# A change to a kernel

A Trainium2 kernel in raw Bass. Each change is traced through the code before it is run; then its result is given, and at the end why.

## The inputs

From the reference program:

~~~python
D_MODEL = 1024
BATCH = 1
SEQ = 256
DEPTH = 2
N_MEM = 256
HEAD_DIM = 64
SWA_HEADS = 8
SWA_KV_HEADS = 2
SWA_GROUP = SWA_HEADS // SWA_KV_HEADS
WINDOW = 128
SB_HEADS = 8
SB_BLOCK = 128
HGRN_HEAD_DIM = 128
HGRN_HEADS = D_MODEL // HGRN_HEAD_DIM
HGRN_CHUNK = 32
XA_HEADS = 4
XA_HEAD_DIM = D_MODEL // XA_HEADS
D_FF = 128 * ((8 * D_MODEL // 3 + 127) // 128)
CONV_WIDTH = 3
ROPE_THETA = 10000.0
EPS = 1e-6
N_EVEN = (DEPTH + 1) // 2
N_ODD = DEPTH // 2
SWA_Q_W = SWA_HEADS * HEAD_DIM
SWA_KV_W = SWA_KV_HEADS * HEAD_DIM
SB_W = SB_HEADS * HEAD_DIM
AB_IN = SWA_Q_W + 2 * SWA_KV_W + 3 * SB_W
AB_OUT = SWA_Q_W + SB_W
N_MIXERS = 2
POOL_WINDOWS = (2, 4, 8, 16)
POOL_GROUPS = len(POOL_WINDOWS)
POOL_GROUP_DIM = D_MODEL // POOL_GROUPS
N_HEADS = 16
N_KV_GROUPS = 4
HEADS_PER_GROUP = N_HEADS // N_KV_GROUPS
HEAD_DIM_2 = D_MODEL // N_HEADS
Q_DIM = N_HEADS * HEAD_DIM_2
KV_DIM = N_KV_GROUPS * HEAD_DIM_2
N_BRANCHES = 3
CMP_STRIDE = 16
CMP_BLOCK = 2 * CMP_STRIDE
def setup_inputs(seed=0):
    out = dict(first_inputs(seed))
    for name, value in second_inputs(seed + 1).items():
        if name != "x":
            out[name + "_2"] = value
    return out
def setup_inputs(seed=0):
    import zlib
    import numpy as np
    out = dict(_drawn_inputs(seed))
    spreads = {}
    factors = {'norm_cross': 8.0,
     'norm_mem': 5.31,
     'swa_q_norm': 5.954,
     'swa_k_norm': 7.579,
     'hgrn_o_norm': 3.441,
     'xa_q_norm': 8.0,
     'xa_k_norm': 7.681,
     'nsa_pe_k_2': 23.017,
     'nsa_pe_v_2': 3.737,
     'swa_sinks': 8.0}
    for name, (base, spread) in spreads.items():
        noise = np.random.default_rng([zlib.crc32(name.encode()), seed]).standard_normal(out[name].shape)
        drawn = base * np.exp(spread * noise) if base else spread * noise
        out[name] = __import__('jax').numpy.asarray(drawn.astype(out[name].dtype))
    for name, factor in factors.items():
        out[name] = (out[name] * factor).astype(out[name].dtype)
    return out
~~~

## The kernel

This version passes the check below. Parts that the changes do not touch are left out, as marked.

~~~python
from contextlib import ExitStack
import concourse.bass as bass
import numpy as np
from concourse import mybir
F32 = mybir.dt.float32
F32R = mybir.dt.float32r
I32 = mybir.dt.int32
U32 = mybir.dt.uint32
ALU = mybir.AluOpType
ACT = mybir.ActivationFunctionType
AX = mybir.AxisListType.X
P = 128
# ... lines 13 to 15 left out
BLK = T
SLOT = 16 * P
QUARTERS = 4
BANKS = 3
RAWS = 6
# ... lines 21 to 24 left out
HALF = MOE_FF // 2
ALPHA = 4.0 ** 0.25
NCMP = 15
# ... lines 28 to 36 left out
        self.name, self.kind, self.n, self.g, self.e, self.a = name, kind, n, g, e, a
# ... lines 38 to 41 left out
    for layer in range(2):
# ... lines 43 to 51 left out
    for name, kind, n in order:
# ... lines 53 to 61 left out
PHASES, PER_EXPERT, SLOTS = plan()
# ... lines 63 to 66 left out
CONST = {}
# ... lines 68 to 84 left out
def build(nc, stream, x_in, mem_in, pos_in, params, consts, stage_consts, w1_in, out):
    ctx = ExitStack()
    with ctx:
# ... lines 88 to 90 left out
        def sb(name, cols, dt=F32):
            at = used[0]
# ... lines 93 to 96 left out
        def over(name, first, cols, dt=F32, skip=0):
            return nc.alloc_sbuf_tensor_at(name, [P, cols], dt, offset=placed[first] + skip * 4)
        def sem(name):
            return ctx.enter_context(nc.semaphore(name))
        raw = [sb(f"raw{i}", SLOT) for i in range(RAWS)]
# ... lines 102 to 106 left out
        ahi = sb("ahi", HALF * BLK, F32R)
        alo = sb("alo", HALF * BLK, F32R)
        hf = sb("hf", NB * BLK)
        rstd = sb("rstd", BLK)
        const = sb("const", N_CONST)
        par = sb("par", N_PARAM)
        stage = sb("stage", 1024)
        zero = sb("zero", P, F32R)
        small = sb("small", 640)
# ... lines 116 to 120 left out
        hg_d0 = over("hg_d0", "ahi", 2048, skip=2048)
        hg_d1 = over("hg_d1", "ahi", 2048, skip=4096)
        mask_r = over("mask_r", "stage", 512, F32R)
        few_r = over("few_r", "work", 12288, F32R)
# ... lines 125 to 130 stand in the diff
            at, size = CONST[name]
            return const[:, at + a:at + (size if n is None else a + n)]
        def R(name, a=0, n=1):
            return par[:, PARAM[name][0] + a:PARAM[name][0] + a + n]
        def W(block, n=1):
            return work[:, block * BLK:(block + n) * BLK]
        def Wc(col, n):
            return work[:, col:col + n]
        def xb(b, n=1):
            return x[:, b * BLK:(b + n) * BLK]
        def banks(b, n=2):
            return ps[:, b:b + n, :].rearrange("p b c -> p (b c)")
        def r3(ap, b):
            return ap.rearrange("p (b c) -> p b c", b=b)
        raw_loaded = [sem(f"raw_loaded{i}") for i in range(RAWS)]
# ... lines 146 to 148 left out
        banks_drained = sem("banks_drained")
# ... lines 150 to 153 left out
        dve_step = sem("dve_step")
# ... lines 155 to 160 left out
        stage_loaded = sem("stage_loaded")
# ... lines 162 to 166 left out
        ident_ready = sem("ident_ready")
# ... lines 168 to 179 left out
        h_ready = sem("h_ready")
# ... lines 181 to 194 left out
        heads_ready = sem("heads_ready")
        dup_ready = sem("dup_ready")
        dup_copied = sem("dup_copied")
        v_turned = sem("v_turned")
        v_copied = sem("v_copied")
        scores_ready = sem("scores_ready")
        mask_rounded = sem("mask_rounded")
        negmax_ready = sem("negmax_ready")
        exp_done = sem("exp_done")
# ... lines 204 to 206 left out
        pv_done = sem("pv_done")
        o_drained = sem("o_drained")
        z_ready = sem("z_ready")
        z_masked = sem("z_masked")
        soft_ready = sem("soft_ready")
        sb_exp = sem("sb_exp")
        sp_ready = sem("sp_ready")
        cs_ready = sem("cs_ready")
        d_ready = sem("d_ready")
        a_ready = sem("a_ready")
        sb_pv_done = sem("sb_pv_done")
# ... lines 218 to 307 left out
        SWA_U, XA_U, NSA_U = 0, (4, 6), 8
        SWA_O, SB_O, XA_O, NSA_O = 0, 4, (8, 10), 12
        PROBS = [Wc(10752, 1024), Wc(11776, 1024), hf[:, 0:1024]]
# ... lines 311 to 316 stand in the diff
        CMP_LANE = 66
        CMP_COLS = (20 * BLK, 24 * BLK)
        CMP_V = Wc(8192, P)
        CMP_P = Wc(8704, 1024)
# ... lines 321 to 323 left out
        HG_OUT = [W((2 * s + 8) if s < 4 else (2 * s - 8 if s < 8 else 2 * s), 2) for s in range(16)]
        SCORE_BANK = (0, 6)
        ident = ident_r[:, :].bitcast(F32)
# ... lines 327 to 338 stand in the diff
        SCALED_AT = {2: 0, 3: 1, "hg": 2, 6: 3, 7: 4, "ln": 5}
        HG_RSTD = 448
        POOL_PAD = 16
        def pool_sums(i):
            return Wc(4352 * i, NB * (POOL_PAD + BLK)).rearrange("p (b t) -> p b t", b=NB)
        def xa_bank(pair):
            return 4 + 2 * pair
# ... lines 346 to 349 left out
        def units(kind):
            if kind == "swa":
                return [(g, qt, 0) for g in range(2) for qt in range(2)]
            if kind == "nsa":
                return [(g, qt, br) for g in range(4) for qt in range(2) for br in range(2)]
# ... lines 355 to 360 stand in the diff
            return (g + odd * PER_EXPERT) % DEPTH
        def at_least(eng, s, value):
# ... lines 363 to 368 stand in the diff
            for layer in range(2):
                s = g - PHASES[f"kv{layer}"].g
                if 4 <= s < 12:
                    return g + 4 if s < 8 else g - 4
            s = g - PHASES["hg_in"].g
            return g + 4 if 0 <= s < 4 else (g - 4 if 4 <= s < 8 else g)
# ... lines 375 to 384 left out
        def _(sp):
            gains = PARAM["norm_mix"][1]
# ... lines 387 to 398 stand in the diff
            def expert_slot(g):
                part, s = divmod(g - FIRST, HALF + HALF // 2)
# ... lines 401 to 403 left out
            with sp.Fori(0, EXPERTS) as e:
                for g in range(FIRST, FIRST + PER_EXPERT):
                    sp.wait_ge(slot_used, e * PER_EXPERT + (g + 1 - RAWS))
                    at, half = expert_slot(g)
                    to = raw[g % RAWS]
                    if half is None:
                        sp.dma_start(to[:, :], stream[e * PER_EXPERT + at]).then_inc(raw_loaded[g % RAWS], 16)
# ... lines 411 to 421 left out
        def _(pool):
# ... lines 423 to 439 left out
        def _(act):
            chain = [0]
            def link(ins):
                chain[0] += 1
                ins.then_inc(act_step, 1)
                act.wait_ge(act_step, chain[0])
# ... lines 446 to 450 left out
            def split_phase(name, then=None):
                ph = PHASES[name]
                for s in range(ph.n):
                    split_hi(ph.g + s + DEPTH)
                    if then is not None and s in then:
                        then[s]()
# ... lines 457 to 489 left out
                        round_quarter(c - 1, x)
            def eps_ap(eps):
# ... lines 492 to 516 stand in the diff
                        act.wait_ge(pt_ready, u + 1)
                        at_least(act, pv_done, u - 1)
                        nc.scalar.activation(r3(PT[u % 2], 4)[:, :, 0:nk], r3(banks(2), 4)[:, :, 0:nk], ACT.Copy).then_inc(pt_copied, 1)
                    if between is not None and step in between:
                        between[step]()
                if kind != "swa":
                    load_log_exp()
# ... lines 524 to 547 left out
            def xa_act(layer, before):
                u0, kv = XA_U[layer], PHASES[f"kv{layer}"]
# ... lines 550 to 565 left out
                def keep_values(j, bank=3):
                    act.wait_ge(v_turned, 2 + 4 * layer + j)
                    nc.scalar.activation(r3(W(24, 8), 2)[:, :, j * 256:(j + 1) * 256], r3(ps[:, bank, :], 2), ACT.Copy).then_inc(v_copied, 1)
                def keep_turned(pair):
                    u = u0 + pair
                    act.wait_ge(pt_ready, u + 1)
                    nc.scalar.activation(PT[u % 2], banks(xa_bank(pair)), ACT.Copy).then_inc(pt_copied, 1)
                for s in range(12):
# ... lines 574 to 579 left out
                        head_rstd_of(1, 46, 4, 2)
                    if s == 6:
# ... lines 582 to 588 stand in the diff
                        load_exp()
# ... lines 590 to 596 stand in the diff
                keep_values(2)
                keep_turned(1)
                keep_values(3, (kv.g + 10) % BANKS)
                split_phase(f"o{layer}")
# ... lines 601 to 609 left out
            act.dma_start(stage[:, :], stage_consts[STAGE["attn"]]).then_inc(stage_loaded, 16)
            load_log_exp()
            act.wait_ge(params_loaded, 32)
            def first_rstd():
                norm_act(0, D, 1e-6)
            def sines():
                act.wait_ge(angles_ready, 1)
                nc.scalar.activation(W(33, 2), W(33, 2), ACT.Sin).then_inc(sines_ready, 1)
                load_log_exp()
            def swa_rstd():
# ... lines 620 to 638 stand in the diff
                for c in range(QUARTERS):
                    act.wait_ge(acc_drained, c + 1)
# ... lines 641 to 644 left out
            act.dma_start(stage[:, :], stage_consts[STAGE["hgrn"]]).then_inc(stage_loaded, 16)
            act.wait_ge(hg_lb, 1)
            nc.scalar.activation(small[:, 416:432], small[:, 400:416], ACT.Exp).then_inc(hg_lb_exp, 1)
            hg = PHASES["hg_in"]
            def gates_of_f():
                act.wait_ge(banks_drained, hg.e + 4)
                nc.scalar.activation(W(32, 8), W(8, 8), ACT.Sigmoid, scale=-1.0)
                nc.scalar.activation(W(8, 8), W(8, 8), ACT.Sigmoid).then_inc(hg_sig, 1)
            def log_decays():
# ... lines 654 to 656 left out
                for h in range(8):
                    ins = nc.scalar.activation(HG_D[0][:, h * BLK:(h + 1) * BLK], W(8 + h), ACT.Ln,
                                               scale=small[:, 440 + h:441 + h], bias=small[:, 432 + h:433 + h])
# ... lines 660 to 831 left out
        def _(pe):
# ... lines 833 to 837 left out
            def keep_warm(bank, n):
                for _ in range(n):
                    mm(ps[:, bank, 0:BLK], zero[:, :], zero[:, :].unsqueeze(1).to_broadcast([P, 2, P]), start=True, stop=True)
# ... lines 841 to 860 left out
            def proj_pe(name, h, then=None, idle=0, norm=None):
                ph = PHASES[name]
                for s in range(ph.n):
                    proj_slot(ph, s, h=h, idle=0 if s else idle, norm=None if s else norm)
                    if then is not None and s in then:
                        then[s]()
# ... lines 867 to 945 left out
            def turn(dst, src):
                return nc.tensor.transpose(dst, src, ident)
            def softmax_pe(kind, u0, o0, q_at, k_at, v_at, cmp=None, between=None):
                us = units(kind)
                branches = 2 if kind == "nsa" else 1
                for step in range(len(us) + 4):
                    if step < len(us):
# ... lines 953 to 970 stand in the diff
                        between[step]()
                    if 3 <= step <= len(us) + 2:
                        u = u0 + step - 3
                        if kind == "nsa" and step == 3:
                            pe.wait_ge(v_copied, 10)
# ... lines 976 to 983 left out
                    if step >= 4:
                        u = u0 + step - 4
                        g, qt, br = us[step - 4]
# ... lines 987 to 997 stand in the diff
                                mm(out_at(h), vc, pc, start=h < 2, stop=False, skip_group_check=True)
                        for h in range(4):
                            at = 2 * place(kind, h)
                            for kt in range(kts):
                                last = mm(out_at(h), v_at(g, h, kt, br), pt[:, (at + kt) * P:(at + kt + 1) * P],
                                          start=(h < 2 and kt == 0 and br == 0 and cmp is None), stop=(kt == kts - 1 and br == branches - 1),
                                          skip_group_check=True)
                        last.then_inc(pv_done, 1)
            def xa_pe(layer, h):
                kv, u0 = PHASES[f"kv{layer}"], XA_U[layer]
# ... lines 1008 to 1013 left out
                def scores(pair):
                    pe.wait_ge(heads_ready, 2 + 2 * layer + pair)
                    for r in range(4):
                        head, qt = 2 * pair + r // 2, r % 2
# ... lines 1018 to 1080 left out
            def first_sums():
                pe.wait_ge(params_loaded, 32)
                folded_norm_pe(1)
            def swa_sums():
                pe.wait_ge(head_sq, 1)
                for b in range(5):
                    last = mm(ps[:, 3 + b // 2, (b % 2) * 256:(b % 2 + 1) * 256], C("ones64"), W(18 + b), start=True, stop=True)
                last.then_inc(head_sums, 1)
            def swa_half_turns():
                pe.wait_ge(rope_in, 1)
                for b in range(5):
                    last = mm(ps[:, 3 + b // 2, (b % 2) * 256:(b % 2 + 1) * 256], C("rot"), W(b), start=True, stop=True)
                last.then_inc(rope_rot, 1)
            def swa_key_copies():
                pe.wait_ge(heads_ready, 1)
# ... lines 1096 to 1149 stand in the diff
            ffn_pe(0, 6, norm=3, idle=18)
            hg = PHASES["hg_in"]
            def hg_rstd_columns():
# ... lines 1153 to 1156 left out
            def hg_turn_values(j):
                pe.wait_ge(banks_drained, hg.e + 9 + j)
# ... lines 1159 to 1163 left out
            def hg_scores(k):
# ... lines 1165 to 1172 left out
                for h in range(8):
                    for n, (ks, qs) in enumerate(pairs):
                        keys = W(32 + h) if lv in ("diag", 7) else d[:, h * BLK:(h + 1) * BLK]
                        queries = W(h) if lv == "diag" else d[:, h * BLK:(h + 1) * BLK]
                        col = h * len(pairs) + n
# ... lines 1178 to 1495 left out
        def _(dve):
            chain, order = [0], [dve_step]
            V = nc.vector
            def step(ins):
                chain[0] = chain[0] + 1
                ins.then_inc(order[0], 1)
            def sync():
                dve.wait_ge(order[0], chain[0])
            def link(ins):
                step(ins)
                sync()
            def split_lo(g, e=0, odd=0):
                dve.wait_ge(hi_ready, e * PER_EXPERT + (g + 1))
                V.tensor_tensor(wlo[g % RAWS][:, :], raw[g % RAWS][:, :], whi[hi_at(g, odd)][:, :].bitcast(F32),
                                ALU.subtract).then_inc(lo_ready[g % RAWS], 1)
            def drain(ph, s, write):
                dve.wait_ge(slot_used, ph.g + s + 1)
                write((ph.g + s) % BANKS, s).then_inc(banks_drained, 1)
            def proj_scaled(name, n, then=None):
                ph = PHASES[name]
                for s in range(ph.n):
# ... lines 1517 to 1523 stand in the diff
            def proj_add(name, alpha=1.0, square=None, then=None):
                ph = PHASES[name]
                for s in range(ph.n):
                    split_lo(ph.g + s + AHEAD)
                    drain(ph, s, lambda bank, s: V.scalar_tensor_tensor(
                        out=xs(s), in0=xs(s), scalar=alpha, in1=ps[:, bank, :], op0=ALU.mult, op1=ALU.add))
                    if square is not None:
                        dve.wait_ge(banks_drained, ph.e + s + 1)
# ... lines 1532 to 1588 left out
            def times_rstd(out_ap, bank):
                return V.tensor_tensor(r3(out_ap, 2), r3(ps[:, bank, :], 2), rstd[:, :].unsqueeze(1).to_broadcast([P, 2, BLK]), ALU.mult)
# ... lines 1591 to 1601 left out
            def layer_norm(i, g_at, last=False):
# ... lines 1603 to 1609 left out
                for c in range(QUARTERS + 2):
# ... lines 1611 to 1615 left out
                    if c >= 2 and not last:
                        dve.wait_ge(hi_done, QUARTERS * HI_AT[f"ln{i}"] + c - 1)
# ... lines 1618 to 1627 stand in the diff
                link(largest)
                link(V.scalar_tensor_tensor(out=small[:, s0:s0 + 4], in0=small[:, s0:s0 + 4], scalar=score_scale(kind),
                                            in1=small[:, 632 + 4 * g:636 + 4 * g], op0=ALU.mult, op1=ALU.min))
                V.tensor_tensor(small[:, s0 + 8:s0 + 12], small[:, s0:s0 + 4], R("sinks", 4 * g, 4), ALU.add).then_inc(negmax_ready, 1)
            def normalise(kind, u, g, qt, br):
                pr, s0, nk = PROBS[u % 3], STATS[u % 3], P * key_tiles(kind, qt)
                dve.wait_ge(exp_done, u + 1)
# ... lines 1635 to 1637 left out
                if kind == "nsa":
                    at = 64 + qt * 48 + g * 12
# ... lines 1640 to 1643 left out
                V.tensor_tensor(part, part, small[:, s0 + 16:s0 + 20].unsqueeze(2).to_broadcast([P, 4, nk]), ALU.mult).then_inc(probs_ready, 1)
            def softmax_dve(kind, u0, o0, o_blocks, between=None):
                us = units(kind)
                branches = 2 if kind == "nsa" else 1
# ... lines 1648 to 1654 stand in the diff
                        normalise(kind, u0 + st - 1, *us[st - 1])
# ... lines 1656 to 1669 stand in the diff
                conv = l is not None
                for i in range(4):
                    ph = PHASES[f"ffn{layer}_{i}"]
# ... lines 1673 to 1733 left out
            def xa(layer, before):
# ... lines 1735 to 1758 left out
                dve.wait_ge(banks_drained, out.e + out.n)
# ... lines 1760 to 1768 left out
                def keep(s):
                    at = 2 * s if s < 4 else (16 + 2 * (s - 4) if s < 8 else 8 + 2 * (s - 8))
# ... lines 1771 to 1779 stand in the diff
                        heads = W(32, 8).rearrange("p (n b c) -> p n b c", n=4, b=2)
                        V.tensor_tensor(heads[:, :, 0], heads[:, :, 0], heads[:, :, 1], ALU.add).then_inc(key_squares_folded, 1)
# ... lines 1782 to 1785 left out
                    if s == 7:
                        scale_heads((0, 1), 16, "xa_q", 42, 2).then_inc(heads_ready, 1)
                    if s == 8:
                        normalise("xa", u0, 0, 0, 0)
                    if s == 9:
                        scale_heads((2, 3), 16, "xa_q", 38, 3).then_inc(heads_ready, 1)
# ... lines 1792 to 1794 left out
                    if 4 <= s < 8:
                        if s == 4:
                            dve.wait_ge(h_ready, QUARTERS * (4 + 6 * layer))
                        dve.wait_ge(banks_drained, kv.e + s + 1)
                        link(V.tensor_tensor(q4(hf, s - 4), W(16 + 2 * (s - 4), 2), W(16 + 2 * (s - 4), 2), ALU.mult))
# ... lines 1800 to 1806 stand in the diff
            def attention_whole(outputs):
                dve.wait_ge(o_drained, outputs)
                V.memset(small[:, 639:640], 0.0).then_inc(h_ready, QUARTERS)
# ... lines 1810 to 1823 left out
            dve.wait_ge(params_loaded, 32)
            V.tensor_copy(ident_r[:, :], C("ident")).then_inc(ident_ready, 1)
# ... lines 1826 to 1831 stand in the diff
                link(V.tensor_copy(ang, pos.bitcast(I32)))
                link(V.tensor_scalar(ang, ang, C("invf"), None, ALU.mult))
                link(V.tensor_scalar(turns, ang, float(1.0 / (2.0 * np.pi)), ROUND, ALU.mult, ALU.add))
# ... lines 1835 to 1842 left out
            def swa_squares():
                dve.wait_ge(banks_drained, 3)
                V.tensor_tensor(W(18, 5), W(0, 5), W(0, 5), ALU.mult).then_inc(head_sq, 1)
            def swa_normed():
                dve.wait_ge(head_rstd, 1)
                step(V.scalar_tensor_tensor(out=W(0, 4), in0=W(0, 4), scalar=R("swa_q"), in1=W(23, 4), op0=ALU.mult, op1=ALU.mult))
                V.scalar_tensor_tensor(out=W(4), in0=W(4), scalar=R("swa_k"), in1=W(27), op0=ALU.mult, op1=ALU.mult).then_inc(rope_in, 1)
            def swa_rope():
                dve.wait_ge(rope_in, 1)
                sync()
                dve.wait_ge(rope_rot, 1)
                dve.wait_ge(sines_ready, 1)
                rope(W(0, 5), banks(3, 3)[:, 0:5 * BLK], 5, W(34), W(33), W(28, 5)).then_inc(heads_ready, 1)
# ... lines 1856 to 1890 stand in the diff
            link(V.tensor_tensor(small[:, 408:416], R("lb", 0, 8), R("lb", 8, 8), ALU.max))
            step(V.tensor_tensor(small[:, 400:408], R("lb", 0, 8), small[:, 408:416], ALU.subtract))
            V.tensor_tensor(small[:, 408:416], R("lb", 8, 8), small[:, 408:416], ALU.subtract).then_inc(hg_lb, 1)
# ... lines 1894 to 1897 left out
            V.tensor_scalar(small[:, 440:448], small[:, 432:440], -1.0, 1.0, ALU.mult, ALU.add).then_inc(hg_lb_ready, 1)
# ... lines 1899 to 2353 left out
    swa = (k <= q) & (k + P > q)
# ... lines 2355 to 2363 left out
    nsa = np.concatenate([by_query(k <= q), np.cos(ang), np.sin(ang)], 1)
# ... lines 2365 to 2368 left out
    for layer in range(2):
# ... lines 2370 to 2384 left out
    stream = _stream(v)
# ... lines 2386 to 2414 left out
~~~

## The check

Each version is built for the chip and then run in the instruction-level simulator with its race detector on. The run must end, and the outputs must be finite and agree with the reference within bounds. A version can fail by a data race, a semaphore race, a deadlock, NaN or inf, wrong values, a read of memory that it has not written, or a refusal by the build. The simulator fills memory that was never written with NaN and refuses most reads of bytes that still belong to an earlier tile.

## Change 1, to the kernel above

~~~diff
--- before.py
+++ after.py
@@ -125,6 +125,7 @@
         ident_r = over("ident_r", "const", P, F32R)
         rope_tmp = over("rope_tmp", "alo", 4 * BLK)
         sb_z = over("sb_z", "alo", 3072)
+        sb_t = over("sb_t", "ahi", 1536, skip=2048)
         ps = ctx.enter_context(nc.psum_tensor("ps", [P, 8, 512], F32))
         assert used[0] <= nc.sbuf_base, (used[0], nc.sbuf_base)
         def C(name, a=0, n=None):
@@ -311,6 +312,7 @@
         MEAN_BANK = (4, 0, 3, 0)
         STATS = (0, 32, 576)
         PT = [probs_t[:, 1024 * i:1024 * (i + 1)] for i in range(2)]
+        AB_SLOTS = (0, 1, 2, 3, 5, 4, 6, 7, 8)
         NSA_SLOTS = (4, 5, 0, 1, 2, 3, 6, 8, 7, 9)
         ROPED = (0, 2, 4, 6, 12, 16)
         ROPE_BANK = (3, 4, 5, 6, 3, 4)
@@ -327,12 +329,19 @@
         halves = lambda t, half: t.rearrange("p (n t) -> p n t", t=2 * half)
         hg_tiles = lambda t: t.rearrange("p (h n t) -> p h n t", h=8, n=2)
         HG_A = W(40, 12).rearrange("p (h n t) -> p h n t", h=8, n=3)
-        SB_T = [Wc(4608 + 1024 * i, 1024) for i in range(4)]
-        SB_Z = [sb_z[:, 1024 * i:1024 * (i + 1)] for i in range(3)] + [W(14, 4)]
+        SB_KEPT = BLK + P
+        SB_T = [sb_t[:, 2 * SB_KEPT * i:2 * SB_KEPT * (i + 1)] for i in range(2)] + [Wc(4608 + 2 * SB_KEPT * i, 2 * SB_KEPT) for i in range(2)]
+        SB_Z = [sb_z[:, 2 * SB_KEPT * i:2 * SB_KEPT * (i + 1)] for i in range(4)]
+        by_head = lambda t: t.rearrange("p (h c) -> p h c", h=2)
+        in_banks = lambda: banks(6).rearrange("p (h c) -> p h c", h=2)[:, :, 0:SB_KEPT]
         def place(kind, h):
             return (h % 2) * 2 + h // 2
-        def sb_bank(u):
-            return 2 + 2 * (u % 2)
+        def scores_of(kind, u, nk):
+            if kind == "swa" and u % 2 == 0:
+                return r3(banks(4)[:, BLK:BLK + 512], 4)
+            return r3(banks(0 if kind == "swa" else SCORE_BANK[u % 2]), 4)[:, :, 0:nk]
+        def sliding_out(o):
+            return ps[:, 4, 0:BLK] if o % 2 == 0 else ps[:, 5, BLK:512]
         def key_tiles(kind, qt):
             return 1 if kind != "xa" and qt == 0 else 2
         HI_AT = {0: 0, 2: 1, 3: 2, 4: 3, "hg": 4, 6: 5, 7: 6, "pool": 7, "ln0": 8, "ln1": 9}
@@ -355,6 +364,10 @@
             assert False, kind
         def score_scale(kind):
             return 256 ** -0.5 if kind == "xa" else 64 ** -0.5
+        def sliding_drained(o):
+            return 2 * o + 1
+        def breaking_drained(u):
+            return 2 * u + 2
         def o_bank(kind, o):
             return 4 + o % 2
         def hi_at(g, odd=0):
@@ -363,6 +376,8 @@
             if not (isinstance(value, int) and value <= 0):
                 eng.wait_ge(s, value)
         def source_of(g):
+            if g < len(AB_SLOTS):
+                return AB_SLOTS[g]
             p = g - PHASES["nsa_in"].g
             if 0 <= p < len(NSA_SLOTS):
                 return PHASES["nsa_in"].g + NSA_SLOTS[p]
@@ -387,12 +402,12 @@
             sp.dma_start(x[:, :], x_in).then_inc(x_loaded, 16)
             sp.dma_start(par[:, 0:gains], params[:, 0:gains]).then_inc(gain_loaded, 16)
             for k in range(2):
-                sp.dma_start(raw[k][:, :], stream[k]).then_inc(raw_loaded[k], 16)
+                sp.dma_start(raw[k][:, :], stream[source_of(k)]).then_inc(raw_loaded[k], 16)
             sp.dma_start(const[:, :], consts).then_inc(params_loaded, 16)
             sp.dma_start(par[:, gains:], params[:, gains:]).then_inc(params_loaded, 16)
             sp.dma_start(Wc(10752, 256).bitcast(I32), pos_in).then_inc(positions_loaded, 16)
             for k in range(2, RAWS):
-                sp.dma_start(raw[k][:, :], stream[k]).then_inc(raw_loaded[k], 16)
+                sp.dma_start(raw[k][:, :], stream[source_of(k)]).then_inc(raw_loaded[k], 16)
             def load(g, source):
                 sp.wait_ge(slot_used, g + (1 - RAWS))
                 sp.dma_start(raw[g % RAWS][:, :], stream[source]).then_inc(raw_loaded[g % RAWS], 16)
@@ -492,25 +507,24 @@
                 return C("eps6") if eps == 1e-6 else C("eps5")
             def load_exp():
                 act.preload_act_table_set("exp_and_others")
-            def exponentials(kind, u, nk, bank):
+            def exponentials(kind, u, nk, scores):
                 act.wait_ge(negmax_ready, u + 1)
-                probs, s0, scores = PROBS[u % 3], STATS[u % 3], banks(bank)
+                probs, s0 = PROBS[u % 3], STATS[u % 3]
                 if kind == "swa":
                     nc.scalar.activation(small[:, s0 + 12:s0 + 16], small[:, s0 + 8:s0 + 12], ACT.Exp)
                 for h in range(4):
-                    ins = nc.scalar.activation(probs[:, h * 256:h * 256 + nk], scores[:, h * 256:h * 256 + nk],
+                    ins = nc.scalar.activation(probs[:, h * 256:h * 256 + nk], scores[:, h],
                                                ACT.Exp, scale=1.0 if kind == "nsa" else score_scale(kind), bias=small[:, s0 + h:s0 + h + 1],
                                                accum_out=small[:, s0 + 4 + h:s0 + 5 + h])
                 ins.then_inc(exp_done, 1)
             def softmax_act(kind, u0, between=None):
-                if kind != "nsa":
-                    load_exp()
                 if between is not None:
                     between[-1]()
                 us = units(kind)
                 for step in range(len(us) + 2):
                     if step < len(us):
-                        exponentials(kind, u0 + step, P * key_tiles(kind, us[step][1]), SCORE_BANK[(u0 + step) % 2])
+                        nk = P * key_tiles(kind, us[step][1])
+                        exponentials(kind, u0 + step, nk, scores_of(kind, u0 + step, nk))
                     if step >= 2:
                         u = u0 + step - 2
                         nk = P * key_tiles(kind, us[step - 2][1])
@@ -582,7 +596,7 @@
                         head_rstd_of(2, 42, 6, 1)
                     if s == 7:
                         load_exp()
-                        exponentials("xa", u0, 256, xa_bank(0))
+                        exponentials("xa", u0, 256, r3(banks(xa_bank(0)), 4))
                         load_log_exp()
                     if s == 8:
                         head_rstd_of(3, 40, 7, 1)
@@ -590,7 +604,7 @@
                     if s == 9:
                         keep_values(0)
                         keep_turned(0)
-                        exponentials("xa", u0 + 1, 256, xa_bank(1))
+                        exponentials("xa", u0 + 1, 256, r3(banks(xa_bank(1)), 4))
                         load_log_exp()
                     if s == 10:
                         keep_values(1)
@@ -620,19 +634,17 @@
                 act.wait_ge(head_sums, 1)
                 link(nc.scalar.activation(W(23, 5), banks(3, 3)[:, 0:5 * BLK], ACT.Ln, scale=1.0 / 64, bias=C("eps6")))
                 nc.scalar.activation(W(23, 5), W(23, 5), ACT.Exp, scale=-0.5).then_inc(head_rstd, 1)
-            split_phase("ab_in", {0: first_rstd, 1: sines, 3: swa_rstd})
             def sb_small(u):
                 act.wait_ge(z_masked, u + 1)
+                act.wait_ge(heads_ready, 1) if u == 2 else None
                 link(nc.scalar.activation(SB_T[u], SB_Z[u], ACT.Abs))
-                nc.scalar.activation(SB_T[u], SB_T[u], ACT.Exp, scale=-1.0).then_inc(sb_exp, 1)
-            softmax_act("swa", SWA_U, {u - 1: lambda u=u: sb_small(u) for u in range(4)})
-            for u in range(4):
-                act.wait_ge(sb_exp, u + 1)
+                link(nc.scalar.activation(SB_T[u], SB_T[u], ACT.Exp, scale=-1.0))
                 nc.scalar.activation(SB_T[u], SB_T[u], ACT.Ln, bias=1.0).then_inc(soft_ready, 1)
-            for u in range(4):
+            def sb_weights(u):
                 act.wait_ge(d_ready, u + 1)
-                at_least(act, sb_pv_done, u - 1)
-                nc.scalar.activation(PT[u % 2], SB_Z[u], ACT.Exp).then_inc(a_ready, 1)
+                nc.scalar.activation(SB_T[u], SB_Z[u], ACT.Exp).then_inc(a_ready, 1)
+            split_phase("ab_in", {0: first_rstd, 1: sines, 3: swa_rstd, **{5 + u: lambda u=u: sb_small(u) for u in range(3)}})
+            softmax_act("swa", SWA_U, {-1: lambda: sb_small(3), **{1 + u: lambda u=u: sb_weights(u) for u in range(4)}})
             xa_act(0, "ab_out")
             rms_act(3)
             def hg_input():
@@ -953,18 +965,17 @@
                         u = u0 + step
                         g, qt, br = us[step]
                         nk = P * key_tiles(kind, qt)
-                        bank = SCORE_BANK[u % 2]
+                        scores = scores_of(kind, u, nk)
                         if step >= 2:
                             pe.wait_ge(exp_done, u - 1)
                         m0 = P if kind == "nsa" and qt == 1 else 0
-                        for _ in range(2 if kind == "swa" or step < 3 else 1):
+                        for _ in range(2 if kind == "nsa" and step < 3 else 1):
                             for j in range(2):
-                                mm(r3(ps[:, bank + j, :], 2)[:, :, m0:nk], ident_r[:, :],
+                                mm(scores[:, 2 * j:2 * j + 2, m0:nk], ident_r[:, :],
                                    mask_r[:, qt * 256 + m0:qt * 256 + nk].unsqueeze(1).to_broadcast([P, 2, nk - m0]),
                                    start=True, stop=False, skip_group_check=True)
                         for h in range(4):
-                            at = place(kind, h)
-                            last = mm(ps[:, bank + at // 2, (at % 2) * 256:(at % 2) * 256 + nk], q_at(g, h, qt), k_at(g, h, br)[:, 0:nk],
+                            last = mm(scores[:, place(kind, h)], q_at(g, h, qt), k_at(g, h, br)[:, 0:nk],
                                       start=False, stop=True, skip_group_check=True)
                         last.then_inc(scores_ready, 1)
                     if between is not None and step in between:
@@ -987,11 +998,13 @@
                         o = o0 + (step - 4) // branches
                         kts = key_tiles(kind, qt)
                         pe.wait_ge(pt_copied, u + 1)
-                        if br == 0:
+                        if kind == "swa":
+                            at_least(pe, o_drained, sliding_drained(o - 2))
+                        elif br == 0:
                             at_least(pe, o_drained, o - 1)
-                        bank = o_bank(kind, o)
+                        out = sliding_out(o) if kind == "swa" else ps[:, o_bank(kind, o), 0:BLK]
                         pt = PT[u % 2]
-                        out_at = lambda h: ps[64 * (h % 2):64 * (h % 2) + 64, bank, (h // 2) * P:(h // 2 + 1) * P]
+                        out_at = lambda h: out[64 * (h % 2):64 * (h % 2) + 64, (h // 2) * P:(h // 2 + 1) * P]
                         if cmp is not None and br == 0:
                             for h in range(4):
                                 vc, pc = cmp(g, h, qt)
@@ -1096,54 +1109,62 @@
                 for g in range(2):
                     last = mm(ps[:, 3, g * 256:(g + 1) * 256], C(f"dup{g}"), W(4), start=True, stop=True)
                 last.then_inc(dup_ready, 1)
-            proj_pe("ab_in", 1, then={0: first_sums, 3: swa_sums, 5: swa_half_turns, 7: swa_key_copies})
-            pe.wait_ge(banks_drained, PHASES["ab_in"].e + PHASES["ab_in"].n)
-            for tt in range(2):
-                turn(ps[:, 4, tt * P:(tt + 1) * P], W(5)[:, tt * P:(tt + 1) * P])
-                for b in range(4):
-                    last = turn(ps[:, 5 + tt, b * P:(b + 1) * P], W(14 + b)[:, tt * P:(tt + 1) * P])
-            last.then_inc(v_turned, 1)
-            pe.wait_ge(dup_copied, 1)
-            pe.wait_ge(v_copied, 1)
-            pe.wait_ge(mask_rounded, 1)
-            pe.wait_ge(ident_ready, 1)
             def sb_scores(u):
-                at_least(pe, z_masked, u - 1)
+                pe.wait_ge(banks_drained, 5 if u < 2 else 7)
+                at_least(pe, z_masked, u)
                 for h in range(2):
                     rows = slice(64 * h, 64 * h + 64)
                     for kt in range(2):
-                        last = mm(ps[:, sb_bank(u) + h, kt * 256:(kt + 1) * 256], W(10 + u)[rows, kt * P:(kt + 1) * P], W(6 + u)[rows, :],
-                                  start=True, stop=True)
+                        last = mm(ps[:, 6 + h, kt * 256:kt * P + 256], W(10 + u)[rows, kt * P:(kt + 1) * P],
+                                  W(6 + u)[rows, kt * P:BLK], start=True, stop=True)
                 last.then_inc(z_ready, 1)
-            sb_scores(0)
-            sb_scores(1)
+            def sb_running_sums(u):
+                pe.wait_ge(sp_ready, u + 1)
+                if u == 0:
+                    pe.wait_ge(z_masked, 4)
+                else:
+                    pe.wait_ge(d_ready, u)
+                for h in range(2):
+                    lo_t, hi_t = SB_T[u][:, h * SB_KEPT:h * SB_KEPT + BLK], SB_T[u][:, h * SB_KEPT + BLK:(h + 1) * SB_KEPT]
+                    mm(ps[:, 6 + h, 0:BLK], C("ge"), lo_t, start=True, stop=False, skip_group_check=True)
+                    mm(ps[:, 6 + h, P:BLK], C("ones"), hi_t, start=False, stop=True, skip_group_check=True)
+                    last = mm(ps[:, 6 + h, BLK:SB_KEPT], C("ge"), hi_t, start=False, stop=True, skip_group_check=True)
+                last.then_inc(cs_ready, 1)
+            def sb_products(u):
+                pe.wait_ge(a_ready, u + 1)
+                if u < 2:
+                    pe.wait_ge(d_ready, 4)
+                else:
+                    pe.wait_ge(o_drained, breaking_drained(u - 2))
+                for h in range(2):
+                    for kt in range(2):
+                        last = mm(ps[64 * h:64 * h + 64, 6 + u % 2, kt * P:BLK], Wc(9728 + kt * 512 + (2 * u + h) * 64, 64),
+                                  SB_T[u][:, h * SB_KEPT + kt * BLK:h * SB_KEPT + BLK + kt * P], start=(kt == 0), stop=(kt == 1), skip_group_check=True)
+                last.then_inc(sb_pv_done, 1)
+            def after_ab_slot(s):
+                if s == 3:
+                    swa_sums()
+                if s == 7:
+                    swa_key_copies()
+                if s >= 5:
+                    sb_scores(s - 5)
+                if s == 5:
+                    swa_half_turns()
+            proj_pe("ab_in", 1, then={0: first_sums, **{s: lambda s=s: after_ab_slot(s) for s in range(3, 9)}})
+            pe.wait_ge(banks_drained, PHASES["ab_in"].e + PHASES["ab_in"].n)
+            for tt in range(2):
+                turn(ps[:, 0, tt * P:(tt + 1) * P], W(5)[:, tt * P:(tt + 1) * P])
+                for b in range(4):
+                    last = turn(ps[:, 1 + tt, b * P:(b + 1) * P], W(14 + b)[:, tt * P:(tt + 1) * P])
+            last.then_inc(v_turned, 1)
+            pe.wait_ge(dup_copied, 1)
+            pe.wait_ge(mask_rounded, 1)
+            pe.wait_ge(ident_ready, 1)
             softmax_pe("swa", SWA_U, SWA_O,
                        lambda g, h, qt: W(2 * g + h // 2)[64 * (h % 2):64 * (h % 2) + 64, qt * P:(qt + 1) * P],
                        lambda g, h, br: W(35 + g)[64 * (h % 2):64 * (h % 2) + 64, :],
                        lambda g, h, kt, br: Wc(9472 + kt * P + g * 64, 64),
-                       between={0: lambda: sb_scores(2), 1: lambda: sb_scores(3), 3: lambda: pe.wait_ge(z_masked, 4)})
-            keep_warm(7, 8)
-            for u in range(4):
-                pe.wait_ge(sp_ready, u + 1)
-                at_least(pe, d_ready, u - 1)
-                sp_t, bank = SB_T[u], 2 * (u % 2)
-                for h in range(2):
-                    lo_t, hi_t = sp_t[:, h * 512:h * 512 + 256], sp_t[:, h * 512 + 256:h * 512 + 512]
-                    mm(ps[:, bank + h, 0:256], C("ge"), lo_t, start=True, stop=False)
-                    mm(ps[:, bank + h, 0:256], C("ones"), hi_t, start=False, stop=True)
-                    last = mm(ps[:, bank + h, 256:512], C("ge"), hi_t, start=True, stop=True)
-                last.then_inc(cs_ready, 1)
-            pe.wait_ge(o_drained, 4)
-            for u in range(4):
-                keep_warm(7, 8 if u == 0 else 4)
-                pe.wait_ge(a_ready, u + 1)
-                o = SB_O + u
-                at_least(pe, o_drained, o - 1)
-                for h in range(2):
-                    for kt in range(2):
-                        last = mm(ps[64 * h:64 * h + 64, 4 + 2 * (o % 2), 0:256], Wc(9728 + kt * 512 + (2 * u + h) * 64, 64),
-                                  PT[u % 2][:, h * 512 + kt * 256:h * 512 + (kt + 1) * 256], start=(kt == 0), stop=(kt == 1))
-                last.then_inc(sb_pv_done, 1)
+                       between={**{u: lambda u=u: sb_running_sums(u) for u in range(4)}, **{4 + u: lambda u=u: sb_products(u) for u in range(4)}})
             proj_pe("ab_out", 2, {1: lambda: folded_norm_pe(2)})
             xa_pe(0, 3)
             two_part_norm_pe(3, 4)
@@ -1517,7 +1538,9 @@
                     split_lo(ph.g + s + AHEAD)
                     if s == 0:
                         dve.wait_ge(rstd_ready, n + 1)
-                    drain(ph, s, lambda bank, s: times_rstd(W(2 * s, 2), bank))
+                    drain(ph, s, lambda bank, s: V.scalar_tensor_tensor(
+                        out=r3(W(2 * AB_SLOTS[s], 2), 2), in0=r3(ps[:, bank, :], 2), scalar=64 ** -0.5 if AB_SLOTS[s] in (3, 4) else 1.0,
+                        in1=rstd[:, :].unsqueeze(1).to_broadcast([P, 2, BLK]), op0=ALU.mult, op1=ALU.mult))
                     if then is not None and s in then:
                         then[s]()
                 dve.wait_ge(banks_drained, ph.e + ph.n)
@@ -1618,10 +1641,10 @@
                         low_quarter(c - 2, x)
                 if last:
                     dve.wait_ge(x_ready, QUARTERS * (i + 1))
-            def maxima(kind, u, g, nk, bank):
+            def maxima(kind, u, g, scores):
                 s0 = STATS[u % 3]
                 dve.wait_ge(scores_ready, u + 1)
-                largest = V.tensor_reduce(small[:, s0:s0 + 4], r3(banks(bank), 4)[:, :, 0:nk], AX, ALU.max, negate=True)
+                largest = V.tensor_reduce(small[:, s0:s0 + 4], scores, AX, ALU.max, negate=True)
                 if kind == "nsa":
                     largest.then_inc(negmax_ready, 1)
                     return
@@ -1648,7 +1671,7 @@
                 for st in range(len(us) + 4):
                     if st < len(us):
                         g, qt, br = us[st]
-                        maxima(kind, u0 + st, g, P * key_tiles(kind, qt), SCORE_BANK[(u0 + st) % 2])
+                        maxima(kind, u0 + st, g, scores_of(kind, u0 + st, P * key_tiles(kind, qt)))
                     if between is not None and st in between:
                         between[st]()
                     if 1 <= st <= len(us):
@@ -1656,14 +1679,27 @@
                     if st >= 4:
                         u = u0 + st - 4
                         g, qt, br = us[st - 4]
-                        if br == branches - 1:
+                        if kind == "swa":
+                            sliding_kept(st - 4)
+                        elif br == branches - 1:
                             o = o0 + (st - 4) // branches
                             dve.wait_ge(pv_done, u + 1)
-                            evacuate(o, o_blocks(g), qt * P, o_bank(kind, o))
-            def evacuate(o, blocks, col, bank, width=P):
+                            evacuate(o_blocks(g), qt * P, banks(o_bank(kind, o)))
+            def sliding_kept(u):
+                dve.wait_ge(pv_done, u + 1)
+                evacuate((2 * (u // 2), 2), (u % 2) * P, sliding_out(u))
+                dve.wait_ge(sb_pv_done, u + 1)
+                evacuate((4 + u, 1), 0, ps[:, 6 + u % 2, :], BLK)
+                if u % 2:
+                    dve.wait_ge(o_drained, sliding_drained(u))
+                    V.memset(small[:, 639:640], 0.0).then_inc(h_ready, 1 if u == 1 else 2)
+                if u == 3:
+                    dve.wait_ge(o_drained, breaking_drained(u))
+                    V.memset(small[:, 638:639], 0.0).then_inc(h_ready, 1)
+            def evacuate(blocks, col, outputs, width=P):
                 b0, n = blocks
                 view = lambda t: t[:, :].rearrange("p (b c) -> p b c", b=NB)[:, b0:b0 + n, col:col + width]
-                src = banks(bank)[:, 0:n * width].rearrange("p (b c) -> p b c", b=n)
+                src = outputs[:, 0:n * width].rearrange("p (b c) -> p b c", b=n)
                 link(V.tensor_copy(view(hh), src))
                 V.tensor_tensor(view(hl), src, view(hh).bitcast(F32), ALU.subtract).then_inc(o_drained, 1)
             def conv_ffn(layer, l, alpha, after=None):
@@ -1771,9 +1807,9 @@
                     drain(kv, s, lambda bank, s: V.tensor_copy(W(at, 2), ps[:, bank, :]))
                 for s in range(12):
                     if s == 8:
-                        maxima("xa", u0, 0, 256, xa_bank(0))
+                        maxima("xa", u0, 0, r3(banks(xa_bank(0)), 4))
                     if s == 10:
-                        maxima("xa", u0 + 1, 0, 256, xa_bank(1))
+                        maxima("xa", u0 + 1, 0, r3(banks(xa_bank(1)), 4))
                     split_lo(kv.g + s + AHEAD)
                     if s == 4:
                         dve.wait_ge(xa_key_squares, layer + 1)
@@ -1800,7 +1836,7 @@
                         fold_into(512 * (s - 4), 512 * (s - 4) + BLK, BLK).then_inc(xa_squares, 1)
                 for pair in range(2):
                     dve.wait_ge(pv_done, u0 + pair + 1)
-                    evacuate(XA_O[layer] + pair, (4 * pair, 4), 0, xa_bank(pair), BLK)
+                    evacuate((4 * pair, 4), 0, banks(xa_bank(pair)), BLK)
                     dve.wait_ge(o_drained, XA_O[layer] + pair + 1)
                     V.memset(small[:, 638 + pair:639 + pair], 0.0).then_inc(h_ready, 2)
                 proj_add(f"o{layer}", square=4 * layer + 3)
@@ -1826,6 +1862,11 @@
             def round_mask(loads):
                 dve.wait_ge(stage_loaded, 16 * loads)
                 V.tensor_copy(mask_r[:, :], stage[:, 0:512]).then_inc(mask_rounded, 1)
+            def round_attention_mask():
+                round_mask(1)
+                step(V.tensor_copy(stage[:, 512 + BLK:512 + SB_KEPT], stage[:, 1024 - P:1024]))
+                step(V.tensor_scalar(small[:, 632:640], R("sinks", 0, 8), -1.0, None, ALU.mult))
+                sync()
             def angles():
                 dve.wait_ge(positions_loaded, 16)
                 ang, turns, pos = W(43), W(44), W(42)
@@ -1856,35 +1897,35 @@
             def swa_keys_copied():
                 dve.wait_ge(dup_ready, 1)
                 V.tensor_copy(W(35, 2), ps[:, 3, :]).then_inc(dup_copied, 1)
-            proj_scaled("ab_in", 0, {0: angles, 1: lambda: round_mask(1), 2: swa_squares, 4: swa_normed, 6: swa_rope, 8: swa_keys_copied})
-            step(V.tensor_scalar(W(6, 4), W(6, 4), 64 ** -0.5, None, ALU.mult))
-            step(V.tensor_scalar(small[:, 632:640], R("sinks", 0, 8), -1.0, None, ALU.mult))
-            dve.wait_ge(v_turned, 1)
-            step(V.tensor_copy(W(37), ps[:, 4, 0:256]))
-            V.tensor_copy(W(38, 4), banks(5)).then_inc(v_copied, 1)
-            dve.wait_ge(stage_loaded, 16)
             def sb_masked(u):
                 dve.wait_ge(z_ready, u + 1)
-                V.tensor_tensor(r3(SB_Z[u], 2), r3(banks(sb_bank(u)), 2), stage[:, 512:1024].unsqueeze(1).to_broadcast([P, 2, 512]),
+                V.tensor_tensor(by_head(SB_Z[u]), in_banks(), stage[:, 512:512 + SB_KEPT].unsqueeze(1).to_broadcast([P, 2, SB_KEPT]),
                                 ALU.add).then_inc(z_masked, 1)
-            sb_masked(0)
-            sb_masked(1)
-            softmax_dve("swa", SWA_U, SWA_O, lambda g: (2 * g, 2), {0: lambda: sb_masked(2), 1: lambda: sb_masked(3)})
-            for st in range(9):
-                if st < 4:
-                    u = st
-                    dve.wait_ge(soft_ready, u + 1)
-                    V.scalar_tensor_tensor(out=SB_T[u], in0=SB_Z[u], scalar=0.0, in1=SB_T[u], op0=ALU.max, op1=ALU.add).then_inc(sp_ready, 1)
-                if 1 <= st < 5:
-                    u = st - 1
-                    dve.wait_ge(cs_ready, u + 1)
-                    V.tensor_tensor(SB_Z[u], SB_Z[u], banks(2 * (u % 2)), ALU.subtract).then_inc(d_ready, 1)
-                if st >= 5:
-                    u = st - 5
-                    dve.wait_ge(sb_pv_done, u + 1)
-                    o = SB_O + u
-                    evacuate(o, (4 + u, 1), 0, 4 + 2 * (o % 2), BLK)
-            attention_whole(SB_O + 4)
+            def sb_soft(u):
+                dve.wait_ge(soft_ready, u + 1)
+                V.scalar_tensor_tensor(out=SB_T[u], in0=SB_Z[u], scalar=0.0, in1=SB_T[u], op0=ALU.max, op1=ALU.add).then_inc(sp_ready, 1)
+            def sb_left(u):
+                dve.wait_ge(cs_ready, u + 1)
+                V.tensor_tensor(by_head(SB_Z[u]), by_head(SB_Z[u]), in_banks(), ALU.subtract).then_inc(d_ready, 1)
+            def after_ab_drain(s):
+                if s == 8:
+                    swa_keys_copied()
+                if s >= 5:
+                    sb_masked(s - 5)
+                if s == 6:
+                    swa_rope()
+                if s >= 7:
+                    sb_soft(s - 7)
+            proj_scaled("ab_in", 0, {0: angles, 1: round_attention_mask, 2: swa_squares, 4: swa_normed,
+                                     **{s: lambda s=s: after_ab_drain(s) for s in range(5, 9)}})
+            dve.wait_ge(v_turned, 1)
+            step(V.tensor_copy(W(37), ps[:, 0, 0:256]))
+            V.tensor_copy(W(38, 4), banks(1)).then_inc(v_copied, 1)
+            def beside_sliding(st):
+                if st < 2:
+                    sb_soft(st + 2)
+                sb_left(st)
+            softmax_dve("swa", SWA_U, SWA_O, lambda g: (2 * g, 2), {st: lambda st=st: beside_sliding(st) for st in range(4)})
             xa(0, "ab_out")
             rms_norm(3, x, "norm_ffn", 0)
             conv_ffn(0, 0, 1.0, lambda c: low_gained(4, c, 8))
~~~

### Trace

1. Hunks in order.
- `sb_t`: 1536 columns over `ahi`, from column 2048.
- `AB_SLOTS` reorders the nine ab_in weight slots.
- `SB_T`, `SB_Z`: pieces of 2*384 = 768 columns. `scores_of`, `sliding_out`: swa scores and outputs in banks 0, 1, 4, 5. `in_banks`: banks 6, 7.
- `sliding_drained`, `breaking_drained`: counts of `o_drained`.
- `source_of`, initial loads: stream indices.
- ACT: `exponentials` takes a view; `sb_small` and `sb_weights` move into the projection and the softmax.
- PE softmax: scores and output addresses, mask repeats, `o_drained` waits.
- PE ab: `sb_scores`, `sb_running_sums`, `sb_products`; value turns move to banks 0..2; `pe.wait_ge(v_copied, 1)` is deleted.
- DVE: scaled drain, `maxima` view, `sliding_kept`, `evacuate` signature, xa call sites, mask packing, ab schedule.

2. Slot order. Position 4 loads slot 5 and position 5 loads slot 4. The drain writes `W(2 * AB_SLOTS[s], 2)`, so position 4 gives W(10), W(11) and position 5 gives W(8), W(9). `sb_scores(0)` reads W(10), W(6) and `sb_scores(1)` reads W(11), W(7). Both need five drains, and `banks_drained, 5` asks for that. u = 2, 3 read W(12), W(13), W(8), W(9), which need seven drains; the wait is 7. The scale 64 ** -0.5 goes to slots 3 and 4, which are W(6)..W(9), as in the removed `W(6, 4)` step. Closed.

3. Can the three engines deadlock in positions 5..8? At 5, PE issues `sb_scores(0)` (z_ready 1), then the half turns, whose `rope_in` was given at DVE position 4. DVE at 5 masks 0 (z_masked 1). At 6, PE's `sb_scores(1)` waits z_masked 1; DVE masks 1 and ropes using `rope_rot`, already issued. At 7, PE's `swa_key_copies` waits heads_ready 1, given at DVE position 6, and `sb_scores(2)` waits z_masked 2. DVE masks 2 before `sb_soft(0)`, and ACT's `sb_small(0)` waits only z_masked 1. At 8, DVE copies the keys, masks 3 and does `sb_soft(1)`. No cycle shows in the printed lines.

4. SBUF overlaps. `SB_T[2]` is columns 4608..5376 (W18..W20) and `SB_T[3]` is 5376..6144 (W21..W23). The squares are in W18..W22 and the reciprocal roots in W23..W27. ACT waits `heads_ready, 1` at u == 2, after `swa_rope`'s `sync()` following both normalising operations. `SB_Z` fills `alo` 0..3072, where `rope_tmp` also lies, but `swa_rope` passes W(28, 5) as its scratch in the printed call. Who else uses `ahi` at this stage is in left-out lines.

5. Mask packing. The kept columns are 256 for key tile 0 and 128 for key tile 1. `sb_scores` writes 0:256 and, for kt = 1, 256:384, with queries from 128. The stage copy moves 896..1024 to 768..896, so 512..896 holds 384 matching columns, and `sync()` follows. `sb_running_sums` starts at 0:256, adds ones-by-hi at 128:256, then writes 256:384 with start=False. The Trainium skill's PSUM page says the first `first_mm` clears the bits of the whole bank, so the third matmul overwrites stale columns. Closed.

6. Scores. Even u has qt = 0, nk = 128: `banks(4)[:, 256:768]` gives four heads of 128 columns, two in bank 4's upper half and two in bank 5's lower half. Odd u has nk = 256 and fills banks 0 and 1. Output u even is bank 4, 0:256; odd is bank 5, 256:512. At step 4 PE writes bank 4 after pt_copied 1; ACT issued that copy after the exponentials of unit 2, and ACT is a strict FIFO whose exponentials also needed DVE's maxima 2. Bank 4 is then free of readers. Unit 2's scores at step 2 wait exp_done 1. Closed.

7. What do units 1's scores wait for before writing banks 0 and 1? The banks' previous contents are the turned values:
`turn(ps[:, 0, tt * P:(tt + 1) * P], W(5)...)`, `turn(ps[:, 1 + tt, ...], W(14 + b)...)`, then `v_turned`.
DVE reads them with `step(V.tensor_copy(W(37), ps[:, 0, 0:256]))` and `V.tensor_copy(W(38, 4), banks(1)).then_inc(v_copied, 1)`.

PE's waits after the turns, against DVE's position:
- dup_copied 1: given at DVE position 8, before the copies.
- mask_rounded 1: position 1. ident_ready 1: the start.
- Step 0: unit 0 writes banks 4, 5, no wait.
- `sb_running_sums(0)`: sp_ready 1 from `sb_soft(0)` at position 7; z_masked 4 from `sb_masked(3)` at position 8. Both precede the value copies.
- Step 1: `if step >= 2` is false, so the mask matmul with start=True goes to bank 0, then bank 1.

No wait in this list is met by an increment at or after the value copies. The deleted `v_copied` wait was the one that would do it. In the old layout the turns were in banks 4..6 and the wait was present; the new layout puts them exactly where unit 1 scores.

8. Could another path order it? `sb_running_sums(1)` waits d_ready 1, which DVE gives after the copies, but `between[step]` runs after step 1's scores were issued. The `exp_done` wait begins at step 2. Matmuls in PE order say nothing about DVE reads: the skill's overview calls the engines independent processors, ordered only by semaphores. The step 0 matmuls give delay, not order. The access is a write after read across engines on banks 0 and 1, all partitions, overlapping W(37)'s source 0:256 and the bank 1 half of `banks(1)`. PSUM must be guarded per bank and quadrant, so the same pair is also a possible bank collision. The suspicion stands.

9. Later waits. `sb_products(0)` at step 4 waits a_ready 1 and d_ready 4, so V in W(38..41) is written by then. `o_drained` advances as sliding 0, breaking 0, sliding 1, breaking 1: 1, 2, 3, 4. Output 2 waits sliding_drained(0) = 1 and product 2 waits breaking_drained(0) = 2, both given at DVE st = 4, whose inputs are PE step 4. No cycle. `h_ready` gets 1 + 2 + 1 = 4, as `attention_whole` gave. The memsets of small 638 and 639 come after the last maxima, which read the negated sinks.

10. Weighing. Addresses, counts and the new schedule agree in the printed lines. The fault is the missing order between DVE's reads of turned values in banks 0..2 and PE's unit 1 scores into banks 0 and 1. It is present on every schedule as an unordered pair, even where timing leaves the values right, and it precedes anything downstream. The forecast is a data race reported by the detector.

Verdict before the run: it fails with a data race (chance of passing: 9 in 100).

### Result

The version failed with a data race.

~~~text
PsumBankConflict: PSUM bank conflict (core 0): PE WRITE(ps) and the earlier DVE READ(ps) both use PSUM bank 0, partitions 0-31, and nothing orders them: the earlier instruction is DVE instruction #64 and engine PE is only synchronized with DVE instructions through #62.
Prior Instruction I-25648 : DVE TensorCopy wait:S[v_turned]>=1 out=[dt.float32@work_79_set+9472:[[13312, 128], [1, 256]]] in=[dt.float32@ps_set:[[4096, 128], [1, 256]]]  update:S[dve_step]++1
Current Instruction I-5515 :  PE Matmult out=[dt.float32@ps_set:[[4096, 128], [1, 512]]] in=[dt.float32r@mask_r_84_set+256:[[512, 128], [0, 2], [1, 256]], dt.float32r@ident_r_86_set:[[128, 128], [1, 128]]] start_tensor_calc=True stop_tensor_calc=False tile_size=(128, 128) tile_position=(0, 0) 
~~~

## Trying a fix

Step 7 found this: DVE #64, the `W(37)` copy, reads bank 0, while PE is synchronised only through DVE #62 when I-5515, unit 1's mask matmul, overwrites that bank. Restoring the deleted `pe.wait_ge(v_copied, 1)` before `softmax_pe` covers banks 0 to 2, including the second copy's reads.

~~~diff
--- before.py
+++ after.py
@@ -1159,4 +1159,5 @@
             last.then_inc(v_turned, 1)
             pe.wait_ge(dup_copied, 1)
+            pe.wait_ge(v_copied, 1)
             pe.wait_ge(mask_rounded, 1)
             pe.wait_ge(ident_ready, 1)
~~~

`v_copied` rises on the second copy, behind the first in DVE's queue, so both bank reads precede every swa score. DVE reaches it after `v_turned`, already issued, and before `maxima` 0, so no cycle appears; no count changes. The remaining risk is a second fault that this one hid, most likely where `sb_t` lies over `ahi` or where banks 6 and 7 have users in left-out lines. The printed counts agree, which outweighs that. Chance of passing: 85 in 100.

The patched version passed the check.

The run confirms that with the wait restored the check reports no race and the values agree; the patched version was not run on a chip. The patch cures the fault but adds more order than needed: unit 0's scores in banks 4 and 5 and `sb_running_sums(0)` in banks 6 and 7 now wait for the value copies too, so that overlap is given up. The forecast's guess at a hidden fault in left-out lines did not come true.

## Why change 1 failed

The rule is in the Trainium skill's PSUM page: two engines on one bank and quadrant need a semaphore order. Before the change the `v_copied` wait stood ahead of all scores. A chip is exposed too: the page gives `PSUM_COLLISION` with wrong reads for overlapping accesses, and nothing stops the overwrite of unread values. No chip run shows it.

The trace in hindsight. Step 7 decided it: it set each PE wait against DVE's position and named the deleted `v_copied` wait. Step 8 rightly excluded `d_ready` 1, since `between[step]` follows step 1's scores. The pair on bank 1 is likely, not reported. Step 6 closed bank 4 on ScalarE FIFO order: `pt_copied` is raised by a copy that stands behind unit 2's exponentials in that queue. The patched version keeps that path with no added wait and passed, so the check accepts it; no chip run tests it. Step 4 left other users of `ahi` to left-out lines, and the patched version shows no conflict there. The schedule and counts of steps 2 to 6 and 9 passed with it as a whole.

To carry over. When a change moves values to other PSUM banks, or deletes a wait for their evacuation, list every wait the matmul engine makes before its next write to those banks, and check that one is met only after the copies out.
